# A change to a kernel

A Trainium2 kernel in raw Bass. Each change is traced through the code before it is run; then its result is given, and at the end why.

## The inputs

From the reference program:

~~~python
D_MODEL = 1024
BATCH = 1
SEQ = 512
DEPTH = 2
HEAD_DIM = 64
NSA_HEADS = 8
NSA_KV_GROUPS = 1
NSA_HPG = NSA_HEADS // NSA_KV_GROUPS
SB_HEADS = 4
SB_HEAD_DIM = 128
ROPE_THETA = 500000.0
ROT_DIM = HEAD_DIM // 4
CMP_BLOCK = 32
CMP_STRIDE = 16
CMP_HIDDEN = 256
SEL_BLOCK = 64
SEL_TOP_N = 8
WINDOW = 512
Q_BLOCK = 128
D_FF = 4 * D_MODEL
RMS_EPS = 1e-6
NSA_W = NSA_HEADS * HEAD_DIM
KV_W = NSA_KV_GROUPS * HEAD_DIM
SB_W = SB_HEADS * SB_HEAD_DIM
IN_W = NSA_W + 6 * KV_W + 3 * NSA_HEADS + 3 * SB_W + 2 * D_MODEL
GRID_W = 64
CTX_LEN = 256
N_MIXERS = 2
D_FF_2 = 4 * D_MODEL
N_MOD = 6
NORM_EPS = 1e-6
MLA_HEADS = 8
MLA_NOPE = 128
MLA_ROPE = 64
MLA_V = 128
MLA_Q_RANK = 384
MLA_KV_RANK = 256
ROPE_BASE = 10000.0
GLA_HEADS = 4
GLA_DK = D_MODEL // 2 // GLA_HEADS
GLA_DV = D_MODEL // GLA_HEADS
GLA_GATE_RANK = 16
GLA_TAU = 16.0
GLA_CHUNK = 64
_drawn_inputs = setup_inputs
def setup_inputs(seed=0):
    out = dict(first_inputs(seed))
    for name, value in second_inputs(seed + 1).items():
        if name != "x":
            out[name + "_2"] = value
    return out
def setup_inputs(seed=0):
    import zlib
    import numpy as np
    out = dict(_drawn_inputs(seed))
    spreads = {}
    factors = {'ctx_2': 2.671,
     'norm_g_2': 5.792,
     'mla_g_q_2': 8.0,
     'mla_g_kv_2': 8.0,
     'gla_b_gate_2': 6.349,
     'gla_g_o_2': 8.0}
    for name, (base, spread) in spreads.items():
        noise = np.random.default_rng([zlib.crc32(name.encode()), seed]).standard_normal(out[name].shape)
        drawn = base * np.exp(spread * noise) if base else spread * noise
        out[name] = jnp.asarray(drawn.astype(out[name].dtype))
    for name, factor in factors.items():
        out[name] = (out[name] * factor).astype(out[name].dtype)
    return out
~~~

## The kernel

This version passes the check below. Parts that the changes do not touch are left out, as marked.

~~~python
from contextlib import ExitStack, contextmanager
import numpy as np
import concourse.bass as bass
from concourse import mybir
F32 = mybir.dt.float32
F32R = mybir.dt.float32r
I32 = mybir.dt.int32
U32 = mybir.dt.uint32
ALU = mybir.AluOpType
ACT = mybir.ActivationFunctionType
AX_X = mybir.AxisListType.X
P = 128
D = 1024
KT = D // P
SEQ = 512
CTX = 256
TOK = SEQ + CTX
DEPTH = 2
UNIT = 2048
# ... lines 20 to 28 left out
UNITS_QKV = 10
UNITS_CMP = 4
UNITS_MERGE = 12
UNITS_OUT = 4
FF_GROUPS = 8
UNITS_FF = 4 * FF_GROUPS
UNITS_1 = UNITS_QKV + UNITS_MERGE + UNITS_OUT + UNITS_FF
ADA_TURNS = 6 * DEPTH
# ... lines 37 to 42 left out
CH = 64
# ... lines 44 to 71 left out
    return np.concatenate([t[n] for n in CONSTS], 1).astype(np.float32)
# ... lines 73 to 78 left out
    tok = np.arange(SEQ)
# ... lines 80 to 89 left out
class Bag:
    pass
def load_unit(sp, k, n, src, width=UNIT, it=0, per=0):
    if n >= 2:
        sp.wait_ge(k.w_hi, n - 1 + per * it)
        sp.wait_ge(k.w_lo, n - 1 + per * it)
    sp.dma_start(k.raw[:, n % 2, 0:width], src).then_inc(k.w_loaded[n % 2], 16)
def split_hi(act, k, n, used=None, width=UNIT, it=0, per=0):
    act.wait_ge(k.w_loaded[n % 2], 16 * (n // 2 + 1) + 8 * per * it)
    if used is not None:
        act.wait_ge(*used)
    act.activation(k.whi[:, n % 2, 0:width], k.raw[:, n % 2, 0:width], ACT.Copy).then_inc(k.w_hi, 1)
def split_lo(dve, k, n, width=UNIT, it=0, per=0):
    dve.wait_ge(k.w_hi, n + 1 + per * it)
    dve.tensor_tensor(k.wlo[:, n % 2, 0:width], k.raw[:, n % 2, 0:width],
                      k.whi[:, n % 2, 0:width].bitcast(F32), ALU.subtract).then_inc(k.w_lo, 1)
def unit_ready(pe, k, n, it=0, per=0):
    pe.wait_ge(k.w_lo, n + 1 + per * it)
def mm3(pe, outs, whi, wlo, xs, start, stop):
    for c, (out, (xhi, xlo)) in enumerate(zip(outs, xs)):
        pe.matmul(out, whi, xhi, start=start, stop=False)
        pe.matmul(out, whi, xlo, start=False, stop=False)
# ... lines 112 to 119 left out
def dense_tile(pe, k, outs, w_tiles, x_hi, x_lo, tok, x_wait=None, rows=None):
    for i in rows or range(len(w_tiles)):
        whi, wlo = w_tiles[i]
        if x_wait is not None:
# ... lines 124 to 127 left out
def unit_tiles(k, n, off, kt, cols, m):
    out = []
    for i in range(kt):
        a = off + i * cols + m * P
        out.append((k.whi[:, n % 2, a:a + P], k.wlo[:, n % 2, a:a + P]))
    return out
def keep_busy(pe, k, count, bank=4):
    for _ in range(count):
# ... lines 136 to 146 stand in the diff
        self.stat = k.ps[:, 3584:3584 + self.nt]
    def at(self, it):
        return Norm(self.k, self.name, self.src, self.kt, self.tok, self.bank, it, self.sems)
    def act_square(self, act, t):
        k, tok = self.k, self.tok
        if t >= 2:
            act.wait_ge(self.summed, t - 1 + self.kt * self.it)
        act.activation(k.sqt[:, t % 2, 0:tok], self.src[:, t, 0:tok], ACT.Square,
                       scale=float((self.kt * P) ** -0.5)).then_inc(self.squared, 1)
# ... lines 156 to 162 stand in the diff
        for t in range(self.kt):
            if before is not None:
                before(act, t)
            self.act_square(act, t)
            if t == 0:
                self.act_table(act)
        self.act_root(act)
    def pe_add(self, pe, t):
        k = self.k
        pe.wait_ge(self.squared, t + 1 + self.kt * self.it)
        for c0, w in chunks(self.tok):
            last = pe.matmul(self.sums[:, c0:c0 + w], k.c["ones"], k.sqt[:, t % 2, c0:c0 + w],
                             start=t == 0, stop=t == self.kt - 1)
        last.then_inc(self.summed, 1)
    def act_square_behind(self, act, t):
        k, tok = self.k, self.tok
        if t >= 2:
            act.wait_ge(self.gathered, max(1, t - 2))
        act.activation(k.sqt[:, t % 2, 0:tok], self.src[:, t, 0:tok], ACT.Square,
                       scale=float((self.kt * P) ** -0.5)).then_inc(self.squared, 1)
    def dve_gather(self, dve, t):
        k, tok = self.k, self.tok
# ... lines 185 to 187 left out
        dve.wait_ge(self.squared, t + 1)
        if t >= 2:
# ... lines 190 to 195 stand in the diff
        keep_busy(pe, k, 3 * self.nt // 2, 1 if self.tok == SEQ else 3)
        pe.wait_ge(self.gathered, self.kt - 1)
        for c0, w in chunks(self.tok):
            last = pe.matmul(self.sums[:, c0:c0 + w], k.c["ones"], k.acc[:, c0:c0 + w], start=True, stop=True)
        last.then_inc(self.summed, self.kt)
    def pe_all(self, pe, before=5):
        keep_busy(pe, self.k, before * self.pause, self.free)
        for t in range(self.kt):
            self.pe_add(pe, t)
        self.pe_spread(pe)
    def pe_spread(self, pe):
# ... lines 207 to 218 left out
    def dve_all(self, dve):
# ... lines 220 to 223 left out
        for j in range(self.nt):
            dve.tensor_scalar(k.diag[:, j * P:(j + 1) * P], k.c["ident"], k.nst[:, j:j + 1], None,
                              ALU.mult).then_inc(self.diag, 1)
        dve.wait_ge(self.spread, 1 + self.it)
class Normed:
    def __init__(self, k, name, norm, hi, lo, parts):
        self.k, self.norm, self.hi, self.lo, self.parts = k, norm, hi, lo, parts
        self.scaled, self.hi_done, self.lo_done = [k.sem(f"{name}_{s}") for s in ("scaled", "hi_done", "lo_done")]
    def dve(self, dve):
        k, n = self.k, self.norm
        kt = n.kt
        np_ = len(self.parts)
        def lo(t):
            dve.wait_ge(self.hi_done, np_ * (t + 1))
            for c0, w, scale, shift in self.parts:
                src = k.sqt[:, t % 2, c0:c0 + w]
                hi = self.hi[:, t, c0:c0 + w].bitcast(F32)
                dst = self.lo[:, t, c0:c0 + w]
                if shift is None:
                    dve.tensor_tensor(dst, src, hi, ALU.subtract).then_inc(self.lo_done, 1)
# ... lines 244 to 256 left out
    def act(self, act):
        k, n = self.k, self.norm
        np_ = len(self.parts)
        for t in range(n.kt):
            act.wait_ge(self.scaled, np_ * (t + 1))
            for c0, w, scale, shift in self.parts:
                act.activation(self.hi[:, t, c0:c0 + w], k.sqt[:, t % 2, c0:c0 + w], ACT.Identity,
                               bias=0.0 if shift is None else shift[:, t:t + 1]).then_inc(self.hi_done, 1)
    def pe_wait(self, pe, t):
        pe.wait_ge(self.lo_done, len(self.parts) * (t + 1))
class Residual:
    def __init__(self, k, name, norm, x, parts):
        self.k, self.norm, self.x, self.parts = k, norm, x, parts
        self.scaled, self.even, self.odd = [k.sem(f"{name}_{s}") for s in ("scaled", "even", "odd")]
    def add(self, e, t, sem):
        n = self.norm
        e.wait_ge(self.scaled, len(self.parts) * (t + 1))
        e.tensor_tensor(self.x[:, t, 0:n.tok], self.x[:, t, 0:n.tok], n.src[:, t, 0:n.tok], ALU.add).then_inc(sem, 1)
    def dve(self, dve):
        n = self.norm
        for t in range(n.kt):
            for c0, w, scale in self.parts:
                dve.scalar_tensor_tensor(n.src[:, t, c0:c0 + w], n.src[:, t, c0:c0 + w], scale[:, t:t + 1],
                                         n.rb[:, c0:c0 + w], ALU.mult, ALU.mult).then_inc(self.scaled, 1)
# ... lines 281 to 285 left out
    def wait(self, e, t):
        e.wait_ge(self.odd if t % 2 else self.even, t // 2 + 1)
def split_first(dve, k, n, count=2, width=UNIT):
    for m in range(n, n + count):
        dve.wait_ge(k.w_loaded[m % 2], 16 * (m // 2 + 1))
        dve.tensor_copy(k.whi[:, m % 2, 0:width], k.raw[:, m % 2, 0:width]).then_inc(k.w_hi, 1)
    for m in range(n, n + count):
        split_lo(dve, k, m, width)
def first_tiles(pe, k, n, cols, count, tok, x_wait, ready):
# ... lines 295 to 297 left out
    for i in range(KT):
        x_wait(i)
        xs = [(k.hhi[:, i, c0:c0 + cw], k.hlo[:, i, c0:c0 + cw]) for c0, cw in chunks(tok)]
        for j in range(count):
# ... lines 302 to 323 stand in the diff
            for u in range(1, UNITS_QKV):
# ... lines 325 to 334 left out
                else:
                    for t in range(QT):
# ... lines 337 to 342 left out
                        last.then_inc(ready, 1)
# ... lines 344 to 358 stand in the diff
                nonlocal j
                act.wait_ge(ready, j + 1)
                for i, (dst, rows, cols) in enumerate(pairs):
# ... lines 362 to 389 left out
def stage_rope(nc, k, b):
    turned, half1, half2, rotated = k.sem("rope_turned"), k.sem("rope_cos"), k.sem("rope_sin"), k.sem("rope_done")
    gated, flipped = k.sem("gate_sigmoid"), k.sem("value_flipped")
    srcs = [b.q[:, i, :] for i in range(4)] + [b.kk[:, i, :] for i in range(2)]
    dsts = [b.qr[:, i, :] for i in range(4)] + [b.kr[:, i, :] for i in range(2)]
    b.cw_loaded, b.small_loaded = [k.sem(f"cmp_w_loaded{u}") for u in range(4)], k.sem("cmp_small_loaded")
    with nc.Block() as block:
        @block.sync
        def _(sp):
            for u in range(2):
                sp.dma_start(b.cw[:, u, :], b.cw_src[u]).then_inc(b.cw_loaded[u], 16)
            for c in range(2):
                for r in range(2 if c == 0 else 1):
                    sp.dma_start(b.w2[:, c, :, 64 * r:64 * r + 64],
                                 b.w2_src[c].rearrange("(h p) n -> p h n", p=P)).then_inc(b.small_loaded, 16)
                sp.dma_start(b.pe[:, c, :], b.pe_src[c]).then_inc(b.small_loaded, 16)
# ... lines 406 to 418 left out
        def _(pool):
            for i, src in enumerate(srcs):
                if i >= 2:
                    pool.wait_ge(rotated, i - 1)
                pool.tensor_tensor(k.sqt[:, i % 2, 0:SEQ], src, b.cos, ALU.mult).then_inc(half1, 1)
# ... lines 424 to 434 left out
        def _(act):
            act.activation(b.gate_t[0:24, :], b.gate_t[0:24, :], ACT.Sigmoid).then_inc(gated, 1)
            act.wait_ge(flipped, QT)
            act.activation(b.v[:, :, :].rearrange("p a b -> p (a b)"), k.ps[:, 3072:3584], ACT.Copy)
            act.wait_ge(flipped, 2 * QT)
            act.activation(b.gate[:, :, :].rearrange("p a b -> p (a b)"), k.ps[:, 3584:3584 + 96], ACT.Copy)
# ... lines 441 to 604 left out
def stage_causal_attention(nc, k, b):
# ... lines 606 to 609 left out
    SCORES, FLIPS, VALUES = 0, 3 * 512, 6 * 512
# ... lines 611 to 620 left out
    with nc.Block() as block:
        @block.tensor
        def _(pe):
# ... lines 624 to 642 left out
            def values(u, part):
                h, br, j = u // 2, u % 2, QT - 1 - part
                bank = VALUES + (h % 2) * 512
# ... lines 646 to 671 left out
        def _(dve):
# ... lines 673 to 687 left out
            def head_low(h):
                bank, rows = VALUES + (h % 2) * 512, slice(64 * (h % 2), 64 * (h % 2) + 64)
# ... lines 690 to 706 left out
        def _(pool):
            for i in range(STEPS):
                u, h, br, t = at_step(i)
                p = b.p[:, i % P_RING, 0:(t + 1) * P]
                pool.wait_ge(s["inverted"], i + 1)
                pool.tensor_scalar(p, p, stat(i, 2), b.gate[:, t, 3 * h + 1 + br:3 * h + 2 + br], ALU.mult,
                                   ALU.mult).then_inc(s["scaled"], 1)
        @block.scalar
        def _(act):
# ... lines 716 to 731 left out
            def head_high(h):
                bank, rows = VALUES + (h % 2) * 512, slice(64 * (h % 2), 64 * (h % 2) + 64)
# ... lines 734 to 753 left out
        def _(sp):
            for n in range(n0, n0 + 2):
                load_unit(sp, k, n, stream(n))
# ... lines 757 to 797 left out
        def _(pe):
            pe.wait_ge(s["staged"], 1)
            for j in order:
                pe.matmul(k.ps[:, j * 512:j * 512 + SEQ - j * P], b.kst[:, j * P:(j + 1) * P],
                          b.sbq[:, 0, j * P:SEQ], start=True, stop=True).then_inc(s["scored"], 1)
            with pe.Fori(0, SBH - 1) as it:
                head(pe, it, False)
            head(pe, SBH - 1, True)
# ... lines 806 to 850 left out
        def _(act):
            stage_keys(act, 0)
            with act.Fori(0, SBH - 1) as it:
                head_a(act, it, False)
            head_a(act, SBH - 1, True)
# ... lines 856 to 862 left out
        def _(sp):
            with sp.Fori(0, TURNS) as it:
                for u in range(per):
                    load_unit(sp, k, n0 + u + 2, stream(n0 + u + 2 + per * it), it=it, per=per)
# ... lines 867 to 953 left out
def stage_project(nc, k, name, stream, n0, xhi, xlo, y, tok, last_unit, y_norm, split=0, pause=8):
# ... lines 955 to 958 left out
        def _(sp):
            for n in range(n0 + 2, min(n0 + 4 + 2, last_unit)):
                load_unit(sp, k, n, stream(n))
# ... lines 962 to 974 left out
        def _(dve):
            for u in range(split, 2):
                split_lo(dve, k, n0 + u)
            for j in range(KT):
                y_norm.dve_gather(dve, j)
                if j % 2 and j // 2 + 2 < 5:
                    split_lo(dve, k, n0 + j // 2 + 2)
# ... lines 982 to 995 left out
def stage_mlp(nc, k, name, stream, n0, y, hid_hi, hid_lo, tok, post, pre, last_unit, y_norm, post_norm=None,
# ... lines 997 to 999 left out
    if ada:
        loaded = [k.sem(f"{name}_ada_loaded{i}") for i in range(KT)]
# ... lines 1002 to 1004 left out
    res = Residual(k, f"{name}_r", n_post, k.x, post)
# ... lines 1006 to 1011 left out
    with nc.Block() as block:
# ... lines 1013 to 1101 left out
        def _(act):
# ... lines 1103 to 1108 left out
            def scale_rows(it, j):
# ... lines 1110 to 1112 left out
                dst = ada.scaled[:, j % 2, :] if j else ada.context
# ... lines 1114 to 1152 left out
        def _(dve):
# ... lines 1154 to 1158 left out
            def latent_rows(it, j):
                dve.wait_ge(loaded[j], 16 * (it + 1))
                if j:
                    dve.wait_ge(m["latent"], KT * it + j)
                    dve.scalar_tensor_tensor(ada.latent, ada.raw[j], k.cv[:, j, 0:1], ada.latent, ALU.mult,
                                             ALU.add).then_inc(m["latent"], 1)
                else:
                    dve.wait_ge(m["summed"], it)
                    dve.tensor_scalar(ada.latent, ada.raw[0], k.cv[:, 0, 0:1], None, ALU.mult).then_inc(m["latent"], 1)
            def group(it, first, last_group):
                for j in range(T1):
                    dve.wait_ge(s["relu"], T1 * it + j + 1)
                    relu, sq = k.sqt[:, j % 2, 0:tok], squares[j % 2][:, 0:tok]
                    dve.tensor_tensor(sq, relu, relu, ALU.mult).then_inc(s["squared"], 1)
                    dve.wait_ge(s["squared"], T1 * it + j + 1)
# ... lines 1174 to 1180 left out
                for j in range(T2):
# ... lines 1182 to 1186 left out
                    else:
                        dve.tensor_tensor(y[:, j, 0:tok], src, y[:, j, 0:tok], ALU.add).then_inc(s["added"], 1)
# ... lines 1189 to 1194 left out
                if last_group:
                    y_norm.dve_gather(dve, T2 - 1)
            group(0, True, False)
            with dve.Fori(1, FF_GROUPS - 1) as it:
# ... lines 1199 to 1228 stand in the diff
    c1 = float(np.float32(6.28125))
    c2 = float(np.round((two_pi - c1) * 2 ** 21) / 2 ** 21)
    c3 = float(np.float32(two_pi - c1 - c2))
    with nc.Block() as block:
        @block.sync
        def _(sp):
            sp.dma_start(b.pos_i, positions.partition_broadcast(P)).then_inc(loaded, 16)
# ... lines 1236 to 1242 stand in the diff
            def link(ins):
                nonlocal n
# ... lines 1245 to 1248 left out
            dve.wait_ge(loaded, 32)
            link(dve.tensor_copy(turns, b.pos_i))
            link(dve.tensor_scalar(ang, turns, b.inv, None, ALU.mult))
            for i, (dst, shift) in enumerate(((b.sin, 0.0), (b.cos, float(np.pi / 2)))):
# ... lines 1253 to 1255 left out
                link(dve.scalar_tensor_tensor(dst, turns, -c1, ang, ALU.mult, ALU.add))
                link(dve.scalar_tensor_tensor(dst, turns, -c2, dst, ALU.mult, ALU.add))
                link(dve.scalar_tensor_tensor(dst, turns, -c3, dst, ALU.mult, ALU.add))
# ... lines 1259 to 1264 stand in the diff
            act.activation(b.sin, b.sin, ACT.Sin)
            act.activation(b.cos, b.cos, ACT.Sin)
# ... lines 1267 to 1298 stand in the diff
        if c0 < tok:
# ... lines 1300 to 1307 stand in the diff
    with nc.Block() as block:
        @block.sync
# ... lines 1310 to 1318 stand in the diff
                if j % per == 0:
                    unit_ready(pe, k, n0 + j // per)
                if j >= ring:
                    pe.wait_ge(taken, j - ring + 1)
                _, outs = tile_out(k, j % ring, tok)
                last = dense_tile(pe, k, outs, unit_tiles(k, n0 + j // per, 0, KT, cols, j % per), k.hhi, k.hlo, tok)
# ... lines 1325 to 1338 stand in the diff
                base, _ = tile_out(k, j % ring, tok)
                act.activation(out[:, j, 0:tok], k.ps[:, base:base + tok], ACT.Copy).then_inc(taken, 1)
                if j % per == per - 1 and j // per + 2 < n_units:
# ... lines 1342 to 1344 left out
    norm = Norm(k, f"{name}_n", src, kt, TOK, 5)
# ... lines 1346 to 1348 left out
        def _(pe):
            norm.pe_all(pe)
        @block.vector
        def _(dve):
            norm.dve_all(dve)
            normed.dve(dve)
        @block.scalar
        def _(act):
            norm.act_all(act)
            normed.act(act)
def mla_weights_hi(act, k, b, n):
    act.wait_ge(k.w_loaded[n % 2], 16 * (n // 2 + 1))
    act.activation(b.mwhi, b.mraw, ACT.Copy).then_inc(k.w_hi, 1)
def mla_weights_lo(dve, k, b, n):
    dve.wait_ge(k.w_hi, n + 1)
    dve.tensor_tensor(b.mwlo, b.mraw, b.mwhi.bitcast(F32), ALU.subtract).then_inc(k.w_lo, 1)
def stage_key_rope_values(nc, k, b, src, stream, n0):
    halves, added, rounded = k.sem("kr_halves"), k.sem("kr_added"), k.sem("kr_hi")
    ready, hi_done, taken = k.sem("values_ready"), k.sem("values_hi"), k.sem("values_taken")
# ... lines 1368 to 1370 left out
    with nc.Block() as block:
        @block.sync
        def _(sp):
            sp.wait_ge(k.w_lo, n0)
            sp.dma_start(b.mraw, stream(n0 + 1)[:, 0:MLA_U]).then_inc(k.w_loaded[(n0 + 1) % 2], 16)
# ... lines 1376 to 1425 left out
def stage_latent_attention(nc, k, b, stream, n0):
# ... lines 1427 to 1433 left out
    FLIPS, VALUES = 2048, 3072
# ... lines 1435 to 1472 left out
    def turned(i):
        _, w = keys(i % U)
        cols = slice((i % 2) * P, (i % 2) * P + P)
# ... lines 1476 to 1479 left out
        def _(sp):
            for h in range(1, MH):
                sp.wait_ge(k.w_lo, n0 + h)
                sp.dma_start(b.mraw, stream(n0 + h)[:, 0:MLA_U]).then_inc(k.w_loaded[(n0 + h) % 2], 16)
            sp.wait_ge(s["scored"], STEPS)
            for n in range(n0 + MH, n0 + MH + 2):
                load_unit(sp, k, n, stream(n))
# ... lines 1487 to 1622 left out
        def _(pool):
            for i in range(STEPS):
                p = probs(i)
                pool.wait_ge(s["inverted"], i + 1)
                pool.tensor_scalar(p, p, stat(i, 2), k.c["ones"][:, 0:1], ALU.mult, ALU.mult).then_inc(s["scaled"], 1)
# ... lines 1628 to 1685 left out
def stage_gla_heads(nc, k, b, a, stream, n0):
# ... lines 1687 to 1706 left out
    with nc.Block() as block:
        @block.sync
        def _(sp):
            with sp.Fori(0, GH) as it:
                sp.wait_ge(s["biased"], 2 * it)
                sp.dma_start(b.w2s, a["gla_w2"][it]).then_inc(s["small"], 16)
                sp.dma_start(b.bias, a["gla_b"][it]).then_inc(s["small"], 16)
                for u in range(4):
                    load_unit(sp, k, n0 + u + 2, stream(n0 + u + 2 + 4 * it), it=it, per=4)
# ... lines 1716 to 1803 left out
        def _(pool):
            pool.memset(b.y, 0.0).then_inc(s["zeroed"], 1)
            with pool.Fori(0, GH) as it:
                for d in range(2):
                    pool.wait_ge(s["decays"], 2 * it + d + 1)
                    pool.wait_ge(s["taken_k"], it + 1)
                    pool.tensor_tensor(tail[d], tail[d], b.k, ALU.mult).then_inc(s["tilted_p"], 1)
# ... lines 1811 to 1884 left out
        def _(dve):
            split_lo(dve, k, n0)
            split_lo(dve, k, n0 + 1)
            with dve.Fori(0, GH - 1) as it:
                turn_v(dve, it, False)
            turn_v(dve, GH - 1, True)
# ... lines 1891 to 1895 left out
        def turn_a(act, it, last_turn):
# ... lines 1897 to 1903 left out
            for d in range(2):
                act.wait_ge(s["biased"], 2 * it + d + 1)
                act.activation(tail[d], g[d], ACT.Abs).then_inc(s["absd"], 1)
            for d in range(2):
                act.wait_ge(s["absd"], 2 * it + d + 1)
                act.activation(tail[d], tail[d], ACT.Exp, scale=-1.0).then_inc(s["exp1"], 1)
# ... lines 1910 to 1913 left out
            for d in range(2):
                act.wait_ge(s["ends"], 2 * it + d + 1)
                cols = chunked(cum[d])[:, :, CH - 1]
# ... lines 1917 to 1920 left out
                act.activation(b.kt[:, d, :], src, ACT.Exp, scale=-inv_tau).then_inc(s["decays"], 1)
# ... lines 1922 to 1932 left out
            act.wait_ge(s["summed"], it + 1)
# ... lines 1934 to 1946 left out
        def _(act):
            split_hi(act, k, n0)
            split_hi(act, k, n0 + 1)
            with act.Fori(0, GH - 1) as it:
# ... lines 1951 to 1967 stand in the diff
    b.ckv_hi, b.ckv_lo = at("ckv_hi", [P, 2, TOK], F32R, 132), at("ckv_lo", [P, 2, TOK], F32R, 138)
# ... lines 1969 to 1972 left out
    b.sets = [[at(f"{name}_{i}", [P, TOK], F32R, 144 + 15 * i + 3 * j)
               for j, name in enumerate(("qn_hi", "qn_lo", "kn_hi", "kn_lo", "q_rope"))] for i in range(2)]
    b.pt = [[at(f"mla_pt_{part}{i}", [P, TOK // P, 256], F32R, 183 + 12 * i + 6 * j) for j, part in enumerate(("hi", "lo"))]
# ... lines 1976 to 1986 stand in the diff
        n = stage_latent_attention(nc, k, b, stream, n)
        rings(k, "rest", 175)
        n = stage_project(nc, k, "mla_o", stream, n, k.hhi, k.hlo, y, TOK, UNITS_2, mla_norm, pause=14)
# ... lines 1990 to 1996 stand in the diff
    c.lr = low[:, 0, :]
    c.q, c.k, c.v = at("gla_q", [P, SEQ], F32, 117), at("gla_k", [P, TOK], F32, 119), at("gla_v", [P, 6, 256], F32, 122)
    c.sr, c.ke, c.of = at("silu_r", [P, 2, SEQ], F32, 128), at("k_end", [P, 2, TOK], F32, 132), at("gla_o", [P, 2, SEQ], F32, 132)
    c.qt, c.kt = at("q_tilt", [P, 2, SEQ], F32, 138), at("k_tilt", [P, 2, SEQ], F32, 142)
    c.o_hi, c.o_lo = at("gla_o_hi", [P, 2, SEQ], F32R, 138), at("gla_o_lo", [P, 2, SEQ], F32R, 142)
    c.ket, c.state = at("k_end_t", [P, 2, 6, P], F32, 146), at("state", [P, 2, 2, 256], F32, 152)
# ... lines 2003 to 2009 stand in the diff
        @block.vector
        def _(dve):
            dve.memset(c.reset, 1.0).then_inc(r_set, 1)
            dve.wait_ge(r_set, 1)
            dve.memset(c.reset.rearrange("p (c i) -> p c i", i=CH)[:, :, 0:1], 0.0)
    n = stage_gla_heads(nc, k, c, a, stream, n)
    hid_hi, hid_lo = at("hid_hi3", [P, 4, SEQ], F32R, 114), at("hid_lo3", [P, 4, SEQ], F32R, 122)
    y_norm = Norm(k, "mlp1_norm", c.y, KT, SEQ, 5)
# ... lines 2018 to 2020 left out
def second_arrays(g, a):
# ... lines 2022 to 2046 left out
    for h in range(GH):
        out.append(np.concatenate([units(w[:, P * h:P * (h + 1)], KT, P, 1) for w in (wq, wk)], 2))
        out.append(units(wv[:, 256 * h:256 * (h + 1)], KT, 256, 1))
# ... lines 2050 to 2057 stand in the diff
        low[:, 32 * d:32 * d + 16] = w2[d].reshape(16, GH, P).transpose(1, 0, 2)
    a["gla_w2"] = low
    a["gla_b"] = np.ascontiguousarray(g["gla_b_gate_2"][0].reshape(2, GH, P).transpose(1, 2, 0))
def rings(k, sec, kb):
    k.whi = k.at(f"w_hi_{sec}", [P, 2, UNIT], F32R, kb)
    k.wlo = k.at(f"w_lo_{sec}", [P, 2, UNIT], F32R, kb + 16)
def first_block(nc, k, a):
    at = k.at
    b = Bag()
# ... lines 2067 to 2075 stand in the diff
    b.qr, b.kr = at("qr", [P, 4, SEQ], F32, 141), at("kr", [P, 2, SEQ], F32, 149)
    b.v, b.gate = at("v", [P, QT, P], F32, 153), at("gate", [P, QT, 24], F32, 155)
# ... lines 2078 to 2093 left out
    b.sp, b.tot, b.a = at("sp", [P, QT, SEQ], F32, 121), at("tot", [P, QT + 1, SEQ], F32, 129), at("sba", [P, QT, SEQ], F32, 139)
# ... lines 2095 to 2100 left out
    for kb in (145, 191):
        raw = at(f"ada_raw{kb}", [P, KT // 2, ADA_W], F32, kb)
        ada.raw = [*ada.raw, *(raw[:, i, :] for i in range(KT // 2))]
    ada.latent, ada.context = at("ada_latent", [P, ADA_W], F32, 177), at("ada_context", [P, ADA_W], F32, 180)
# ... lines 2105 to 2119 stand in the diff
        stage_causal_attention(nc, k, b)
# ... lines 2121 to 2132 stand in the diff
        k.scope = (es, [])
        def sem(name):
            stack, sems = k.scope
            sems.append(stack.enter_context(nc.semaphore(name)))
            return sems[-1]
        @contextmanager
        def sem_scope(*more):
            outer = k.scope
            with ExitStack() as stack:
                k.scope = (stack, [])
                yield
                with nc.Block() as block:
# ... lines 2145 to 2152 stand in the diff
        k.ps = es.enter_context(nc.psum_tensor("ps", [P, 4096], F32))[:]
        origin = -(-nc.sbuf_base // 32) * 32
        def at(name, shape, dt, kb):
            return nc.alloc_sbuf_tensor_at(name, shape, dt, offset=origin + int(kb * 1024))[:]
        k.at = at
        k.consts = consts = at("consts", [P, len(CONSTS) * P], F32, 0)
        k.c = {n: consts[:, i * P:(i + 1) * P] for i, n in enumerate(CONSTS)}
        k.c["eps"] = k.c["small"][:, 0:1]
        k.x = at("x", [P, KT, TOK], F32, 7)
        k.raw = at("w_raw", [P, 2, UNIT], F32, 31)
        k.sqt, k.acc, k.diag = at("sq", [P, 2, TOK], F32, 47), at("acc", [P, TOK], F32, 53), at("diag", [P, TOK], F32, 56)
# ... lines 2164 to 2171 stand in the diff
            def _(sp):
                sp.dma_start(a["out"], k.x[:, :, 0:SEQ]).then_inc(stored, 16)
                sp.wait_ge(stored, 16)
# ... lines 2175 to 2186 left out
def stream_1(w_in, w_nsa_o, w_sb_o, w_out, w_ff1, w_ff2):
    pad = np.zeros((D, 104), w_in.dtype)
    qkv = np.concatenate([w_in[:, :920], pad, w_in[:, 920:2456]], 1)
# ... lines 2190 to 2199 left out
def host_arrays(i):
# ... lines 2201 to 2203 left out
    a["ctx"] = feature_major(g["ctx_2"][0])
# ... lines 2205 to 2215 stand in the diff
def kernel(**inputs):
    import concourse.bacc as _bacc
# ... lines 2218 to 2226 left out
~~~

## The check

Each version is built for the chip and then run in the instruction-level simulator with its race detector on. The run must end, and the outputs must be finite and agree with the reference within bounds. A version can fail by a data race, a semaphore race, a deadlock, NaN or inf, wrong values, a read of memory that it has not written, or a refusal by the build. The simulator fills memory that was never written with NaN and refuses most reads of bytes that still belong to an earlier tile.

## Change 1, to the kernel above

~~~diff
--- before.py
+++ after.py
@@ -136,11 +136,11 @@
         pe.matmul(k.ps[:, bank * 512:bank * 512 + P], k.c["ones"], k.c["ident"], start=True, stop=True)
 class Norm:
     NAMES = ("squared", "summed", "root", "column", "inverse", "diag", "spread", "gathered")
-    def __init__(self, k, name, src, kt, tok, bank, it=0, sems=None):
+    def __init__(self, k, name, src, kt, tok, bank, it=0, sems=None, adds=None):
         self.k, self.src, self.kt, self.tok, self.bank, self.it = k, src, kt, tok, bank, it
         self.nt = tok // P
         self.free, self.pause = 3, bank != 6
-        self.name = name
+        self.name, self.adds = name, adds or kt
         self.sems = sems or [k.sem(f"{name}_{s}") for s in self.NAMES]
         self.squared, self.summed, self.root, self.column, self.inverse, self.diag, self.spread, self.gathered = self.sems
         self.sums = self.rb = k.ps[:, bank * 512:bank * 512 + tok]
@@ -156,7 +156,7 @@
     def act_table(self, act):
         act.activation(self.k.tiny, self.k.c["ones"][:, 0:1], ACT.Sqrt)
     def act_root(self, act):
-        act.wait_ge(self.summed, self.kt * (self.it + 1))
+        act.wait_ge(self.summed, self.adds * (self.it + 1))
         act.activation(self.k.root[:, 0:self.tok], self.sums[0:1, :], ACT.Sqrt,
                        bias=self.k.c["eps"][0:1, 0:1]).then_inc(self.root, 1)
     def act_all(self, act, before=None):
@@ -190,6 +190,32 @@
             dve.wait_ge(self.gathered, t - 1)
         dve.tensor_tensor(acc, k.sqt[:, 0, 0:tok] if t == 1 else acc, k.sqt[:, t % 2, 0:tok],
                           ALU.add).then_inc(self.gathered, 1)
+    def act_square_cols(self, act, i, t, c0, w):
+        k = self.k
+        if i >= 2:
+            act.wait_ge(self.summed, i - 1)
+        act.activation(k.sqt[:, i % 2, c0:c0 + w], self.src[:, t, c0:c0 + w], ACT.Square,
+                       scale=float((self.kt * P) ** -0.5)).then_inc(self.squared, 1)
+    def pe_add_cols(self, pe, i, t, c0, w):
+        k = self.k
+        pe.wait_ge(self.squared, i + 1)
+        pe.matmul(self.sums[:, c0:c0 + w], k.c["ones"], k.sqt[:, i % 2, c0:c0 + w],
+                  start=t == 0, stop=t == self.kt - 1).then_inc(self.summed, 1)
+    def act_context_first(self, act, before=None):
+        for t in range(self.kt):
+            self.act_square_cols(act, t, t, SEQ, CTX)
+        for t in range(self.kt):
+            if before is not None:
+                before(act, t)
+            self.act_square_cols(act, self.kt + t, t, 0, SEQ)
+        self.act_root(act)
+    def pe_context_first(self, pe):
+        for t in range(self.kt):
+            self.pe_add_cols(pe, t, t, SEQ, CTX)
+        keep_busy(pe, self.k, 6, self.free)
+        for t in range(self.kt):
+            self.pe_add_cols(pe, self.kt + t, t, 0, SEQ)
+        self.pe_spread(pe)
     def pe_sum(self, pe):
         k = self.k
         pe.wait_ge(self.gathered, self.kt - 3)
@@ -302,22 +328,21 @@
             last = mm3(pe, outs[j], *w[j][i], xs, i == 0, i == KT - 1)
             if i == KT - 1:
                 last.then_inc(ready, 1)
-def stage_qkv(nc, k, b, stream, first_unit):
-    norm = Norm(k, "n1", k.x, KT, SEQ, 5)
+def stage_qkv(nc, k, b, stream, first_unit, norm):
     normed = Normed(k, "h1", norm, k.hhi, k.hlo, [(0, SEQ, b.g[:, 0, :], None)])
     ready, taken = k.sem("qkv_ready"), k.sem("qkv_taken")
     ring, tiles = 4, 2 * UNITS_QKV - 4 + 2 * QT
     n0 = first_unit
-    g_loaded = k.sem("g_loaded")
+    g_taken = k.sem("g_taken")
     with nc.Block() as block:
         @block.sync
         def _(sp):
-            sp.dma_start(b.g, b.g_src).then_inc(g_loaded, 16)
-            for n in range(n0, n0 + UNITS_QKV):
+            for n in range(n0 + 2, n0 + UNITS_QKV):
                 load_unit(sp, k, n, stream(n))
+            for sem in norm.sems:
+                sp.sem_clear(sem)
         @block.tensor
         def _(pe):
-            norm.pe_all(pe)
             unit_ready(pe, k, n0)
             first_tiles(pe, k, n0, 256, 2, SEQ, lambda i: normed.pe_wait(pe, i), ready)
             j = 2
@@ -344,15 +369,13 @@
                         j += 1
         @block.vector
         def _(dve):
-            split_first(dve, k, n0)
-            norm.dve_all(dve)
-            dve.wait_ge(g_loaded, 16)
+            dve.tensor_copy(b.g, b.g_next).then_inc(g_taken, 1)
+            dve.wait_ge(g_taken, 1)
             normed.dve(dve)
             for u in range(2, UNITS_QKV):
                 split_lo(dve, k, n0 + u)
         @block.scalar
         def _(act):
-            norm.act_all(act)
             normed.act(act)
             j = 0
             def out(pairs, scale=1.0):
@@ -1199,30 +1222,41 @@
                 group(it, False, False)
             group(FF_GROUPS - 1, False, True)
     return last_u
-def stage_residual(nc, k, name, y, tok, post, y_norm=None):
-    norm = y_norm or Norm(k, f"{name}_p", y, KT, tok, 5)
+def stage_residual(nc, k, name, y, tok, post, norm, next_norm=None, next_unit=None, prefetch=None):
     res = Residual(k, f"{name}_r", norm, k.x, post)
     with nc.Block() as block:
+        if prefetch is not None:
+            @block.sync
+            def _(sp):
+                prefetch(sp)
         @block.tensor
         def _(pe):
-            if y_norm is None:
-                norm.pe_all(pe)
-            else:
-                norm.pe_spread(pe)
+            norm.pe_spread(pe)
+            if next_unit is not None:
+                next_norm.pe_context_first(pe)
+            elif next_norm is not None:
+                next_norm.pe_all(pe)
         @block.scalar
         def _(act):
-            if y_norm is None:
-                norm.act_all(act)
-            else:
-                norm.act_root(act)
+            norm.act_root(act)
+            if next_unit is not None:
+                next_norm.act_context_first(act, res.wait)
+                split_hi(act, k, next_unit + 1)
+            elif next_norm is not None:
+                next_norm.act_all(act, res.wait)
         @block.vector
         def _(dve):
             norm.dve_all(dve)
             res.dve(dve)
+            if next_unit is not None:
+                split_first(dve, k, next_unit, 1)
+                split_lo(dve, k, next_unit + 1)
+            if next_norm is not None:
+                next_norm.dve_all(dve)
         @block.gpsimd
         def _(pool):
             res.pool(pool)
-def stage_rope_tables(nc, k, b, positions, inv_freq, inputs):
+def stage_rope_tables(nc, k, b, positions, inv_freq, inputs, norm, stream):
     loaded, chain, sined = k.sem("rt_loaded"), k.sem("rt_chain"), k.sem("rt_sin")
     inputs_loaded, silu = k.sem("inputs_loaded"), k.sem("silu_done")
     two_pi = 2 * np.pi
@@ -1236,7 +1270,12 @@
             sp.dma_start(b.inv, inv_freq).then_inc(loaded, 16)
             for dst, src in inputs:
                 sp.dma_start(dst, src).then_inc(inputs_loaded, 16)
+            for n in range(2):
+                load_unit(sp, k, n, stream(n))
             sp.wait_ge(inputs_loaded, 16 * len(inputs))
+        @block.tensor
+        def _(pe):
+            norm.pe_context_first(pe)
         @block.vector
         def _(dve):
             n = 0
@@ -1259,6 +1298,8 @@
                 link(dve.tensor_scalar(dst, dst, shift, None, ALU.add))
                 link(dve.tensor_scalar(dst, dst, float(np.float32(np.pi)) , -float(np.float32(np.pi)), ALU.min, ALU.max))
             dve.sem_inc(sined, 1)
+            split_first(dve, k, 0)
+            norm.dve_all(dve)
         @block.scalar
         def _(act):
             act.wait_ge(sined, 1)
@@ -1267,32 +1308,23 @@
             act.wait_ge(inputs_loaded, 16 * len(inputs))
             act.activation(k.cv, k.cv, ACT.Silu).then_inc(silu, 1)
             act.wait_ge(silu, 1)
+            norm.act_table(act)
+            norm.act_context_first(act)
 U_DOWN, U_GATE = 3, 1
 U_GLA = 4
 UNITS_2 = U_DOWN + 1 + MH + 4 + UNITS_FF + U_GATE + U_GLA * GH + UNITS_FF
 MLA_SCALE = float(192 ** -0.5)
-def stage_modulation(nc, k, b, a, stream):
-    loaded, biased, scales = k.sem("mod_loaded"), k.sem("mod_biased"), k.sem("mod_scales")
-    with nc.Block() as block:
-        @block.sync
-        def _(sp):
-            for dst, src in ((b.ada_b, a["ada_b"]), (b.g, a["norm_g2"]), (b.axial, a["axial"]), (b.g_q, a["g_q"]),
-                             (b.g_kv, a["g_kv"]), (b.g_o, a["g_o"])):
-                sp.dma_start(dst, src).then_inc(loaded, 16)
-            load_unit(sp, k, 0, stream(0))
-            load_unit(sp, k, 1, stream(1))
-        @block.vector
-        def _(dve):
-            dve.wait_ge(loaded, 96)
-            dve.tensor_tensor(b.mod, b.mod, b.ada_b.unsqueeze(3).to_broadcast([P, ADA_TURNS, KT, 2]),
-                              ALU.add).then_inc(biased, 1)
-            dve.wait_ge(biased, 1)
-            for l in range(DEPTH):
-                for j, (m, plus) in enumerate(((1, 1.0), (2, 0.0), (4, 1.0), (5, 0.0))):
-                    g = b.g[:, l, j, :].unsqueeze(2).to_broadcast([P, KT, 2])
-                    dve.scalar_tensor_tensor(b.sc[:, 4 * l + j, :, :], b.mod[:, 6 * l + m, :, :], plus, g, ALU.add,
-                                             ALU.mult).then_inc(scales, 1)
-            dve.wait_ge(scales, 4 * DEPTH)
+def modulation(dve, k, b):
+    biased, scales = k.sem("mod_biased"), k.sem("mod_scales")
+    dve.tensor_tensor(b.mod, b.mod, b.ada_b.unsqueeze(3).to_broadcast([P, ADA_TURNS, KT, 2]),
+                      ALU.add).then_inc(biased, 1)
+    dve.wait_ge(biased, 1)
+    for l in range(DEPTH):
+        for j, (m, plus) in enumerate(((1, 1.0), (2, 0.0), (4, 1.0), (5, 0.0))):
+            g = b.g[:, l, j, :].unsqueeze(2).to_broadcast([P, KT, 2])
+            dve.scalar_tensor_tensor(b.sc[:, 4 * l + j, :, :], b.mod[:, 6 * l + m, :, :], plus, g, ALU.add,
+                                     ALU.mult).then_inc(scales, 1)
+    dve.wait_ge(scales, 4 * DEPTH)
 def parts_of(b, layer, norm, tok, shift=None):
     out = []
     for v, (c0, w) in enumerate(((0, SEQ), (SEQ, CTX))):
@@ -1300,8 +1332,7 @@
             part = (c0, w, b.sc[:, 4 * layer + norm, :, v])
             out.append(part if shift is None else part + (b.mod[:, 6 * layer + shift, :, v],))
     return out
-def stage_norm_dense(nc, k, name, stream, n0, n_units, width, cols, out, tok, parts, after=2):
-    norm = Norm(k, f"{name}_n", k.x, KT, tok, 5)
+def stage_norm_dense(nc, k, name, stream, n0, n_units, width, cols, out, tok, parts, norm, split=0, after=2, before=None):
     normed = Normed(k, f"{name}_h", norm, k.hhi, k.hlo, parts)
     ready, taken = k.sem(f"{name}_ready"), k.sem(f"{name}_taken")
     ring, per = 4, cols // P
@@ -1310,9 +1341,10 @@
         def _(sp):
             for n in range(n0 + 2, n0 + n_units + after):
                 load_unit(sp, k, n, stream(n))
+            for sem in norm.sems:
+                sp.sem_clear(sem)
         @block.tensor
         def _(pe):
-            norm.pe_all(pe)
             unit_ready(pe, k, n0)
             first_tiles(pe, k, n0, cols, per, tok, lambda i: normed.pe_wait(pe, i), ready)
             for j in range(per, n_units * per):
@@ -1325,14 +1357,15 @@
                 last.then_inc(ready, 1)
         @block.vector
         def _(dve):
-            split_first(dve, k, n0, min(n_units, 2), width)
-            norm.dve_all(dve)
+            if before is not None:
+                before(dve)
+            if split < min(n_units, 2):
+                split_first(dve, k, n0 + split, min(n_units, 2) - split, width)
             normed.dve(dve)
             for u in range(2, n_units):
                 split_lo(dve, k, n0 + u, width)
         @block.scalar
         def _(act):
-            norm.act_all(act)
             normed.act(act)
             for j in range(n_units * per):
                 act.wait_ge(ready, j + 1)
@@ -1951,17 +1984,13 @@
                 turn_a(act, it, False)
             turn_a(act, GH - 1, True)
     return n0 + U_GLA * GH
-def second_block(nc, k, a):
+def second_block(nc, k, a, b):
     at = k.at
-    b = Bag()
-    stream = lambda n: a["stream2"][n]
+    stream = lambda n: a["stream"][DEPTH * UNITS_1 + n]
     k.hhi, k.hlo = at("h_hi_2", [P, KT, TOK], F32R, 60), at("h_lo_2", [P, KT, TOK], F32R, 84)
-    b.axial = at("axial", [P, TOK], F32, 108)
     b.mod = k.mod.rearrange("p (l t v) -> p l t v", t=KT, v=2)
     b.sc = at("norm_scales", [P, 4 * DEPTH, KT, 2], F32, 112.75)
-    b.g_q, b.g_kv, b.g_o = at("g_q", [P, 3], F32, 113.25), at("g_kv", [P, 2], F32, 113.3125), at("g_o", [P, 2], F32, 113.375)
     b.st = at("mla_stat", [P, 8, 3], F32, 113.5)
-    b.ada_b, b.g = at("ada_b", [P, ADA_TURNS, KT], F32, 117), at("norm_g2", [P, DEPTH, 4, KT], F32, 118)
     y = at("y2", [P, KT, TOK], F32, 151)
     down = at("mla_down", [P, 6, TOK], F32, 151)
     b.cq_hi, b.cq_lo = at("cq_hi", [P, 3, TOK], F32R, 114), at("cq_lo", [P, 3, TOK], F32R, 123)
@@ -1976,11 +2005,12 @@
             for i in range(2)]
     hid_hi, hid_lo = at("hid_hi2", [P, 4, TOK], F32R, 127), at("hid_lo2", [P, 4, TOK], F32R, 139)
     rings(k, "second", 175)
-    mla_norm, mlp_norm = Norm(k, "mla_norm", y, KT, TOK, 1), Norm(k, "mlp0_norm", y, KT, TOK, 5)
-    stage_modulation(nc, k, b, a, stream)
+    mla_norm, mlp_norm = Norm(k, "mla_norm", y, KT, TOK, 1), Norm(k, "mlp0_norm", y, KT, TOK, 1)
+    gate_norm = Norm(k, "gate_norm", k.x, KT, TOK, 5)
     n = 0
     with k.sem_scope():
-        n = stage_norm_dense(nc, k, "down", stream, n, U_DOWN, UNIT, 256, down, TOK, parts_of(b, 0, 0, TOK, 0), 1)
+        n = stage_norm_dense(nc, k, "down", stream, n, U_DOWN, UNIT, 256, down, TOK, parts_of(b, 0, 0, TOK, 0), k.x_norm, 2, 1,
+                             lambda dve: modulation(dve, k, b))
         stage_norm(nc, k, "cq", down[:, 0:3, :], 3, b.cq_hi, b.cq_lo, b.g_q)
         stage_norm(nc, k, "ckv", down[:, 3:5, :], 2, b.ckv_hi, b.ckv_lo, b.g_kv)
         n = stage_key_rope_values(nc, k, b, down[:, 5, :], stream, n)
@@ -1990,7 +2020,7 @@
     with k.sem_scope():
         n = stage_mlp(nc, k, "mlp0", stream, n, y, hid_hi, hid_lo, TOK, parts_of(b, 0, 1, TOK), parts_of(b, 0, 2, TOK, 3), UNITS_2,
                       mlp_norm, mla_norm)
-        stage_residual(nc, k, "mlp0r", y, TOK, parts_of(b, 0, 3, TOK), mlp_norm)
+        stage_residual(nc, k, "mlp0r", y, TOK, parts_of(b, 0, 3, TOK), mlp_norm, gate_norm)
     c = Bag()
     c.g_o = b.g_o
     low = at("gate_low", [P, 1, TOK], F32, 114)
@@ -2003,7 +2033,7 @@
     c.reset, c.y = at("chunk_reset", [P, TOK], F32, 156), at("y3", [P, KT, SEQ], F32, 159)
     c.w2s, c.bias, c.decay = at("gate2", [64, P], F32, 59.25), at("gate_bias", [P, 2], F32, 59.8125), at("decay", [P, 2, 12], F32, 59.875)
     n = stage_norm_dense(nc, k, "gate1", stream, n, U_GATE, 1024, P, low, TOK,
-                         parts_of(b, 1, 0, TOK, 0))
+                         parts_of(b, 1, 0, TOK, 0), gate_norm)
     c.o_norm = Norm(k, "o_norm", k.ps[:, 2048:3072].rearrange("p (t q) -> p t q", q=SEQ), 2, SEQ, 6)
     r_set = k.sem("reset_set")
     with nc.Block() as block:
@@ -2050,8 +2080,9 @@
         out.append(units(wr[:, 256 * h:256 * (h + 1)], KT, 256, 1))
         out.append(units(wo[256 * h:256 * (h + 1)], 2, 1024, 1))
     out.append(mlp_units(g["mlp_w1_2"][1], g["mlp_w2_2"][1]))
-    a["stream2"] = np.concatenate(out)
-    assert a["stream2"].shape == (UNITS_2, P, UNIT)
+    out = np.concatenate(out)
+    assert out.shape == (UNITS_2, P, UNIT)
+    a["stream"] = np.concatenate([a["stream"], out])
     w2 = g["gla_w_gate2_2"][0]
     low = np.zeros((GH, 64, P), w2.dtype)
     for d in range(2):
@@ -2067,9 +2098,16 @@
     k.hhi, k.hlo = at("h_hi_1", [P, KT, SEQ], F32R, 60), at("h_lo_1", [P, KT, SEQ], F32R, 76)
     b.cos, b.sin = at("rope_cos", [P, SEQ], F32, 92), at("rope_sin", [P, SEQ], F32, 94)
     b.g, b.inv = at("norm_g1", [P, 4, KT], F32, 96), at("rope_inv", [P, 1], F32, 96.25)
+    b.g_next = at("norm_g_next", [P, 4, KT], F32, 96.5)
+    k.x_norm = Norm(k, "x_norm", k.x, KT, TOK, 5, adds=2 * KT)
+    small_loaded = k.sem("small_loaded")
+    rings(k, "qkv", 175)
+    second = Bag()
+    second_tables(k, second)
     b.pos_i = at("positions_i", [P, SEQ], I32, 97)
     stage_rope_tables(nc, k, b, a["positions"], a["inv_freq"],
-                      [(k.x[:, :, 0:SEQ], a["x"]), (k.x[:, :, SEQ:TOK], a["ctx"]), (k.consts, a["consts"]), (k.cv, a["cvec"])])
+                      [(k.x[:, :, 0:SEQ], a["x"]), (k.x[:, :, SEQ:TOK], a["ctx"]), (k.consts, a["consts"]), (k.cv, a["cvec"]), (b.g_next, a["norm_g"][0])],
+                      k.x_norm, lambda n: a["stream"][n])
     b.sbq, b.sbk, b.sbv = at("sbq", [P, 4, SEQ], F32, 97), at("sbk", [P, 4, SEQ], F32, 105), at("sbv", [P, QT, 512], F32, 113)
     b.q, b.kk, b.vv = at("q", [P, 4, SEQ], F32, 121), at("kk", [P, 2, SEQ], F32, 129), at("vv", [P, SEQ], F32, 133)
     b.kv_cmp, b.gate_t = at("kv_cmp", [P, 2, SEQ], F32, 135), at("gate_t", [24, SEQ], F32, 139)
@@ -2105,15 +2143,14 @@
     ada.scaled = at("ada_scaled", [P, 2, ADA_W], F32, 183)
     y = at("y1", [P, KT, SEQ], F32, 161)
     hid_hi, hid_lo = at("hid_hi1", [P, 4, SEQ], F32R, 129), at("hid_lo1", [P, 4, SEQ], F32R, 137)
-    with nc.Fori(0, DEPTH) as layer, k.sem_scope(*k.w_loaded, k.w_hi, k.w_lo):
-        stream = lambda n: a["stream1"][layer, n]
+    with nc.Fori(0, DEPTH) as layer, k.sem_scope():
+        stream = lambda n: a["stream"][layer * UNITS_1 + n]
         ada.layer, ada.src = layer, lambda n: a["ada_w"][layer, n]
-        b.g_src = a["norm_g"][layer]
         b.w2_src = [a["cmp_w2"][layer, c] for c in range(2)]
         b.cw_src = [a["cmp_w1"][layer, u] for u in range(UNITS_CMP)]
         b.pe_src = [a["cmp_pe"][layer, c] for c in range(2)]
         rings(k, "qkv", 175)
-        n = stage_qkv(nc, k, b, stream, 0)
+        n = stage_qkv(nc, k, b, stream, 0, k.x_norm)
         stage_rope(nc, k, b)
         stage_compress(nc, k, b)
         stage_cmp_attention(nc, k, b)
@@ -2121,12 +2158,32 @@
         stage_stick_breaking(nc, k, b, stream, n)
         rings(k, "mix", 97)
         n = stage_merge(nc, k, b, stream, n)
-        wo_norm, ff_norm = Norm(k, "wo_norm", y, KT, SEQ, 4), Norm(k, "ff_norm", y, KT, SEQ, 5)
+        wo_norm, ff_norm = Norm(k, "wo_norm", y, KT, SEQ, 4), Norm(k, "ff_norm", y, KT, SEQ, 4)
         n = stage_project(nc, k, "wo", stream, n, b.mhi, b.mlo, y, SEQ, UNITS_1, wo_norm, 1)
         n = stage_mlp(nc, k, "ff", stream, n, y, hid_hi, hid_lo, SEQ,
                       [(0, SEQ, b.g[:, 1, :])], [(0, SEQ, b.g[:, 2, :], None)], UNITS_1, ff_norm, wo_norm, ada)
         assert n == UNITS_1
-        stage_residual(nc, k, "ffr", y, SEQ, [(0, SEQ, b.g[:, 3, :])], ff_norm)
+        finished = [sem for sem in k.scope[1] if sem not in ff_norm.sems]
+        def prefetch(sp):
+            for sem in (*k.w_loaded, k.w_hi, k.w_lo):
+                sp.sem_clear(sem)
+            for i in range(2):
+                load_unit(sp, k, i, a["stream"][(layer + 1) * UNITS_1 + i])
+            loads = [(b.g_next, a["norm_g"][layer + 1]), (second.ada_b, a["ada_b"]), (second.g, a["norm_g2"]),
+                     (second.axial, a["axial"]), (second.g_q, a["g_q"]), (second.g_kv, a["g_kv"]), (second.g_o, a["g_o"])]
+            for dst, src in loads:
+                sp.dma_start(dst, src).then_inc(small_loaded, 16)
+            k.clear(sp, finished)
+            sp.wait_ge(small_loaded, 16 * len(loads))
+            sp.sem_clear(small_loaded)
+        rings(k, "qkv", 175)
+        stage_residual(nc, k, "ffr", y, SEQ, [(0, SEQ, b.g[:, 3, :])], ff_norm, k.x_norm, 0, prefetch)
+    return second
+def second_tables(k, b):
+    at = k.at
+    b.axial = at("axial", [P, TOK], F32, 108)
+    b.g_q, b.g_kv, b.g_o = at("g_q", [P, 3], F32, 113.25), at("g_kv", [P, 2], F32, 113.3125), at("g_o", [P, 2], F32, 113.375)
+    b.ada_b, b.g = at("ada_b", [P, ADA_TURNS, KT], F32, 117), at("norm_g2", [P, DEPTH, 4, KT], F32, 118)
 def build(nc, a):
     with ExitStack() as es:
         k = Bag()
@@ -2145,8 +2202,15 @@
                     @block.sync
                     def _(sp):
                         for s in [*k.scope[1], *more]:
-                            sp.sem_clear(s)
+                            if s not in cleared:
+                                sp.sem_clear(s)
                 k.scope = outer
+        cleared = []
+        def clear(sp, sems):
+            for s in sems:
+                sp.sem_clear(s)
+            cleared.extend(sems)
+        k.clear = clear
         k.sem, k.sem_scope = sem, sem_scope
         k.w_loaded = [sem(f"w_loaded{i}") for i in range(2)]
         k.w_hi, k.w_lo = sem("w_hi"), sem("w_lo")
@@ -2164,8 +2228,8 @@
         k.nst, k.root = at("norm_stat", [P, 8], F32, 59), k.acc[0:1, :]
         k.tiny = at("tiny", [P, 1], F32, 207.75)
         k.cv, k.mod = at("cvec", [P, KT, 2], F32, 59.25), at("mod", [P, ADA_TURNS * KT * 2], F32, 207)
-        first_block(nc, k, a)
-        second_block(nc, k, a)
+        second = first_block(nc, k, a)
+        second_block(nc, k, a, second)
         stored = sem("stored")
         with nc.Block() as block:
             @block.sync
@@ -2205,11 +2269,12 @@
     a["positions"] = np.ascontiguousarray(g["positions"][0])
     a["consts"] = const_table()
     a["inv_freq"] = inv_freq_column()
-    a["norm_g"] = np.ascontiguousarray(g["norm_g"].reshape(DEPTH, 4, KT, P).transpose(0, 3, 1, 2))
+    norm_g = g["norm_g"].reshape(DEPTH, 4, KT, P).transpose(0, 3, 1, 2)
+    a["norm_g"] = np.concatenate([norm_g, np.zeros_like(norm_g[:1])])
     a["cmp_pe"] = np.ascontiguousarray(g["cmp_pe"].reshape(DEPTH, 2, 16, P).transpose(0, 1, 3, 2))
     a["cmp_w1"] = g["cmp_w1"].reshape(DEPTH, UNITS_CMP, 8, P, 256).transpose(0, 1, 3, 2, 4).reshape(DEPTH, UNITS_CMP, P, UNIT)
     a["cmp_w2"] = g["cmp_w2"]
-    a["stream1"] = np.stack([stream_1(*(g[n][l] for n in ("w_in", "w_nsa_o", "w_sb_o", "w_out", "w_ff1", "w_ff2")))
+    a["stream"] = np.concatenate([stream_1(*(g[n][l] for n in ("w_in", "w_nsa_o", "w_sb_o", "w_out", "w_ff1", "w_ff2")))
                              for l in range(DEPTH)])
     second_arrays(g, a)
     return a
~~~

### Trace

1. Hunks in order.
 - `Norm` gains `adds`; `act_root` waits `adds * (it + 1)` on `summed`.
 - New `act_square_cols`, `pe_add_cols` and `*_context_first` use `k.sqt`, `squared`, `summed`, and keep-busy bank 3.
 - `stage_qkv` takes a ready norm, loads from `n0 + 2`, clears the norm semaphores and copies `b.g_next` to `b.g`.
 - `stage_residual` gains the next norm, the split of units 0 and 1, and a prefetch.
 - `stage_rope_tables` runs the first norm and loads units 0 and 1.
 - `stage_modulation` becomes a DVE function; `stage_norm_dense` takes a norm, `split` and `before`.
 - `second_block` uses one shared stream; `mlp_norm` moves to bank 1 and `gate_norm` sits at bank 5.
 - `first_block` adds `x_norm` (bank 5, `adds=16`) and early tables; `ff_norm` moves to bank 4. The prefetch clears and loads, and `rings(k, "qkv", 175)` is called before the `ffr` residual.
 - `build` gets `clear`; the host arrays are merged.

2. Does the context-first square ring hold? Trip i=0 and i=1 write `sqt` slots 0 and 1, columns 512 to 767, with no wait. Trip i=2 waits `summed` 1, so matmul 0 has read slot 0. Trip i=8 waits 7, so matmul 6 has read slot 0. Trip i=15 waits 14, after matmul 13. PE waits `squared` i+1. The total is 16, which is `adds`, so `act_root` reads finished sums. The PSUM columns are 2560 to 3071 (bank 5) and 3072 to 3327 (bank 6). Each bank has one group with `start` at t=0, so neither clears the other's written bits. The ring is sound.

3. First use, in the rope-tables stage. ACT squares `k.x` after `inputs_loaded` reaches 16*5, counting `b.g_next`. PE first waits for `squared`, so `ones` and `ident` have landed too. `split_first(dve, k, 0)` waits `w_loaded[0]` and `w_loaded[1]` at 16; `load_unit` with n < 2 has no wait. `rings(k, "qkv", 175)` precedes this stage, so `k.whi` exists. Small tables: `g_next` is 96.5 to 96.625 KiB and `pos_i` starts at 97. Nothing collides here.

4. `stage_qkv` after removal. The removed waits are `g_loaded` and those in the norm calls. `b.g_next` was waited for by SP in the preceding block (`inputs_loaded`, or `small_loaded` at 16*7 = 112). The DVE copy is followed by `wait_ge(g_taken, 1)`. Of the norm's results only `norm.rb` is used in the block, and `dve_all` had already waited for `spread`. The clears of `norm.sems` therefore meet no live wait. Unit 2 waits `w_hi` 1 and `w_lo` 1, already at 2.

5. Prefetch bookkeeping. The weight semaphores are cleared at the start of the residual block, after the MLP block. `finished` is built before `Residual` makes its semaphores and excludes those of `ff_norm`, so none in use is in the list. The stream index at layer 1 is 2*58+1 = 117, inside the joined stream. `norm_g` has a third, zero row for `layer + 1 = 2`. Destinations 108 to 111, 113.25 to 113.4, 117 and 118 KiB lie in the old "mix" rings (97 to 129), no longer read in this block. The tables are written again on layer 1, so their loss during layer 1 does no harm.

6. PSUM in the residual. `ff_norm` holds bank 4, `x_norm` banks 5 and 6, keep-busy bank 3, `stat` bank 7. `x_norm` reaches its root only after 16 sums. Those need residual tiles, which need the `ff_norm` scale, after its DVE chain has waited for `spread`. Reuse of `root`, `nst` and `diag` is thus ordered.

7. Does anything live sit under the rings at 175? `y = at("y1", [P, KT, SEQ], F32, 161)` takes 8*512*4 = 16384 bytes, so 161 to 177 KiB. Tile t occupies 161+2t to 163+2t, so tile 7 is 175 to 177. `k.whi` is 2*2048*4 = 16384 bytes at 175 to 191. Slot 0 is 175 to 183, so its first 512 columns are exactly `y[:, 7, :]`. `raw` (31 to 47) and `wlo` (191 to 207) do not touch `y`.

8. Who uses `y[:, 7]` in this block, and what orders the new write after it? `res.dve` scales it in place and increments `scaled` to 8. `Residual.add` waits for 8 and reads `n.src[:, 7, :]`, then increments `odd` to 4. Adds are issued through `res.pool(pool)` on GpSimd; which parities go to which engine is in lines left out. Semaphores `even` and `odd` suggest one per engine, with odd tiles on Pool. Next on DVE comes `split_first(dve, k, next_unit, 1)`. Its only wait before its `tensor_copy` is `w_loaded[0]` at 16, which the early prefetch meets independently of Pool. Then `tensor_copy` writes `whi[:, 0, :]`. No printed DVE line waits for `odd`; ACT alone does, through `res.wait`. If Pool adds tile 7, its read can still be running, or not begun, when DVE overwrites those 2 KiB. Engines run in parallel and only a semaphore orders them, as the Trainium skill's architecture page states. If DVE adds tile 7, no printed DVE wait covers that add either.

9. ACT's `split_hi` of unit 1 writes 183 to 191, beyond `y`, so that slot has no overlap.

10. A second question: can `w_hi` be met by the wrong increment? DVE increments it for unit 0, and ACT for unit 1 once `act_context_first` ends. `split_lo` of unit 0 waits for 1. Nothing orders ACT's increment after DVE's copy: the load of unit 0 could lag while ACT finishes. The wait then could be met by ACT's increment. On likely timing DVE is far ahead, since ACT still needs all squares and the root. This is a semaphore hazard, later than the overlap.

11. Is there a cycle? DVE waits `w_hi` 2 from ACT, ACT waits `summed` 16 from PE, and PE waits for ACT's squares; these need only residual adds already issued. The chain ends.

12. Second block. `gate_norm` uses `pe_all` and `act_all` with `adds = kt`, and the root waits for 8. `y2` is 151 to 175, so it stops where the rings begin. `modulation` waits `scales` 8 before `normed.dve`, and ACT follows through `scaled`. The tables were awaited in the prefetch.

13. Weighing. The overlap of `whi` slot 0 with `y[:, 7]` is met in the first layer's residual, ahead of the `w_hi` ambiguity. That Pool owns the odd adds is made likely by the printed semaphore split but not proved. The forecast is a data race between DVE's `tensor_copy` into `whi` and Pool's last read of `y`, with the semaphore race as the second candidate.

Verdict before the run: it fails with a data race (chance of passing: 22 in 100).

### Result

The version read memory that it had not written, or went out of bounds.

~~~text
RuntimeError: Attempt to read data for sbuf tensor w_hi_qkv_341 (id: 89) accessed memory that's potentially conflicting with
  - w_hi_qkv_66 (line 2220, 
~~~

## Trying a fix

The message, cut after "line 2220,", names reader `w_hi_qkv_341` and earlier owner `w_hi_qkv_66`. `rings(k, "qkv", 175)` calls `alloc_sbuf_tensor_at` each time. The call before `stage_rope_tables` likely made 66, which `split_first` fills; the layer's call likely made 341, through which `stage_qkv` reads. The residual's ring and "second" repeat the slip. Each address needs one tensor pair, kept in `rings`. Steps 8 and 10 remain: DVE must wait for tile 7's add, and ACT's unit-1 increment must follow DVE's unit-0 increment. Also, `prefetch` clears the weight semaphores in the residual block, unordered before DVE's `w_loaded` wait, which the old count could satisfy; the clears need an earlier block.

~~~diff
--- before.py
+++ after.py
@@ -1242,5 +1242,5 @@
             if next_unit is not None:
                 next_norm.act_context_first(act, res.wait)
-                split_hi(act, k, next_unit + 1)
+                split_hi(act, k, next_unit + 1, (k.w_hi, next_unit + 1))
             elif next_norm is not None:
                 next_norm.act_all(act, res.wait)
@@ -1250,4 +1250,5 @@
             res.dve(dve)
             if next_unit is not None:
+                res.wait(dve, KT - 1)
                 split_first(dve, k, next_unit, 1)
                 split_lo(dve, k, next_unit + 1)
@@ -2091,6 +2092,7 @@
     a["gla_b"] = np.ascontiguousarray(g["gla_b_gate_2"][0].reshape(2, GH, P).transpose(1, 2, 0))
 def rings(k, sec, kb):
-    k.whi = k.at(f"w_hi_{sec}", [P, 2, UNIT], F32R, kb)
-    k.wlo = k.at(f"w_lo_{sec}", [P, 2, UNIT], F32R, kb + 16)
+    if kb not in k.rings:
+        k.rings[kb] = (k.at(f"w_hi_{sec}", [P, 2, UNIT], F32R, kb), k.at(f"w_lo_{sec}", [P, 2, UNIT], F32R, kb + 16))
+    k.whi, k.wlo = k.rings[kb]
 def first_block(nc, k, a):
     at = k.at
@@ -2165,7 +2167,10 @@
         assert n == UNITS_1
         finished = [sem for sem in k.scope[1] if sem not in ff_norm.sems]
+        with nc.Block() as block:
+            @block.sync
+            def _(sp):
+                for sem in (*k.w_loaded, k.w_hi, k.w_lo):
+                    sp.sem_clear(sem)
         def prefetch(sp):
-            for sem in (*k.w_loaded, k.w_hi, k.w_lo):
-                sp.sem_clear(sem)
             for i in range(2):
                 load_unit(sp, k, i, a["stream"][(layer + 1) * UNITS_1 + i])
@@ -2212,4 +2217,5 @@
             cleared.extend(sems)
         k.clear = clear
+        k.rings = {}
         k.sem, k.sem_scope = sem, sem_scope
         k.w_loaded = [sem(f"w_loaded{i}") for i in range(2)]
~~~

All users of the rings at 175 now name one tensor pair, so units split in one stage are read under the same owner in the next. The added waits order tile 7 and `w_hi`, and the separate block puts the clears before every new wait. No cycle arises, since DVE's copy needs only its load and the adds. The remaining risk is a hidden fault in left-out lines, such as the PSUM banks that `stage_mlp` uses beside the moved norms. A pass is likelier than not. Chance of passing: 72 in 100.

The patched version passed the check.

The run confirms the patch as a whole in the simulator; it was not run on a chip. The ring edits change handles, not addresses, so that part only quiets the check. "Each address needs one tensor pair" is too strict: the version before change 1 made separate pairs at 175 for "qkv", "rest" and "second" and passed; only units written under one pair and read under another need it. The waits and clear block add real order, but no run tested them alone. Tile 7's wait rests on left-out lines. "needs only its load and the adds" is false: the copy also follows `norm.dve_all` and `res.dve`. The clears no longer overlap the residual; a semaphore raised after them would also do.

## Why change 1 failed

The rule comes from the check's own text: most reads of bytes that still belong to an earlier tile are refused. Before the change, `split_first(dve, k, n0)` in `stage_qkv` wrote units 0 and 1 through the handle that was then read. Base, shape and dtype of the two handles are identical, so this read would get the right bytes on a chip; only the checker objects.

The trace in hindsight. Step 3 is true as far as it goes but stops short: "`rings(k, "qkv", 175)` precedes this stage, so `k.whi` exists". It did not notice that the loop calls `rings` again before `stage_qkv`. Step 4 checked the wait of unit 2 but not under which handle `stage_qkv` reads units 0 and 1, and its list of removed waits leaves out those of the removed `split_first(dve, k, n0)`. The printed body of `rings` and the removed `split_first` showed it. Step 12 skipped `rings(k, "second", 175)`, although `split` of 2 makes `down` read units split under "qkv".

Step 5 accepted the clears. Nothing there ordered DVE's wait on `w_loaded[0]` after SP's `sem_clear`, so an old count could meet it.

Steps 8 and 10 named hazards that the patched version orders with waits. Neither gave this message, and whether either would fail was not run. At step 10 ACT's increment was ordered neither after DVE's wait nor after the increment which that wait counts, so it could race. Step 13's forecast of a data race was wrong: the run stopped at the refused read. The byte counts of steps 7 and 12 hold.

To carry over. When a change moves a buffer's first write into an earlier stage, check that the later read uses the same allocation. A helper that allocates on every call makes a new tensor over the same bytes, even under the same section name.
